# A change to a kernel

A Trainium2 kernel in raw Bass. Each change is traced through the code before it is run; then its result is given, and at the end why.

## The inputs

From the reference program:

~~~python
D_MODEL = 1024
BATCH = 1
SEQ = 1024
DEPTH = 1
DEC_BATCH = 8
DEC_SEQ = 8
PAST_LEN = 2048
PAGE_SIZE = 128
MIX_A = 512
A_GROUPS = 4
A_GW = MIX_A // A_GROUPS
CHUNK = 128
N_HEADS = 8
N_KV = 2
HEAD_DIM = 64
GQA = N_HEADS // N_KV
MIX_B = N_HEADS * HEAD_DIM
WINDOW = 128
IN_COLS = 2 * MIX_A + (N_HEADS + 2 * N_KV) * HEAD_DIM
REL_BUCKETS = 32
REL_MAX_EXACT = REL_BUCKETS // 2
REL_MAX_DIST = 128
N_MEM = 256
MEM_HEADS = 4
MEM_HEAD_DIM = 128
MEM_INNER = MEM_HEADS * MEM_HEAD_DIM
PEER_HEADS = 8
PEER_KEYS = 128
PEER_N = PEER_KEYS * PEER_KEYS
PEER_HALF = 128
PEER_QDIM = 2 * PEER_HALF
PEER_TOPK = 16
PEER_BLOCK = 128
EPS = 1e-6
kernel_name = 'hymba_gmlp_swa_peer_step'
~~~

The reference program's inputs, by name, type and shape:

~~~text
x_prompt: float32 [1, 1024, 1024]
x_sample: float32 [8, 8, 1024]
mem_prompt: float32 [1, 256, 1024]
cache_swa_k: float32 [1, 8, 128, 2, 64]
cache_swa_v: float32 [1, 8, 128, 2, 64]
cache_mem_k: float32 [1, 8, 256, 4, 128]
cache_mem_v: float32 [1, 8, 256, 4, 128]
norm_mix_g: float32 [1, 1024]
w_in: float32 [1, 1024, 1792]
ln_v_g: float32 [1, 512]
ln_v_b: float32 [1, 512]
spatial_w: float32 [1, 4, 128, 128]
spatial_b: float32 [1, 4, 128]
attn_sinks: float32 [1, 8]
rel_bias: float32 [32, 8]
norm_a_out_g: float32 [1, 512]
norm_b_out_g: float32 [1, 512]
w_out: float32 [1, 1024, 1024]
norm_mem_g: float32 [1, 1024]
norm_memsrc_g: float32 [1, 1024]
w_mq: float32 [1, 1024, 512]
w_mk: float32 [1, 1024, 512]
w_mv: float32 [1, 1024, 512]
w_mo: float32 [1, 512, 1024]
norm_ffn_g: float32 [1, 1024]
peer_wq: float32 [1, 1024, 2048]
peer_keys: float32 [1, 8, 2, 128, 128]
peer_u: float32 [1, 16384, 1024]
peer_v: float32 [1, 16384, 1024]
norm_final_g: float32 [1024]
~~~

## The kernel

This version passes the check below. Parts that the changes do not touch are left out, as marked.

~~~python
import numpy as np
import concourse.bass as bass
from concourse import mybir
from concourse.alu_op_type import AluOpType as ALU
F32 = mybir.dt.float32
F32R = mybir.dt.float32r
U32 = mybir.dt.uint32
ACT = mybir.ActivationFunctionType
AX = mybir.AxisListType
D = 1024
DC = D // 128
SEQ, DEC_B, DEC_L = 1024, 8, 8
SAMPLE = DEC_B * DEC_L
T = SEQ + SAMPLE
NT = SEQ // 128
# ... lines 16 to 21 left out
WIN = 128
SKEYS = WIN + DEC_L
NMEM, MH, MD = 256, 4, 128
MW = MH * MD
PH, PK, TOPK = 8, 128, 16
HK = PH * TOPK
NEG = -1e30
GONE = -3.0e38
# ... lines 30 to 60 stand in the diff
                      wsT, wsS, sbias, sbiasS, rel, sinks, w_mq, w_mk, w_mv, w_mo, wq, keysT, u_t, v_w,
                      consts, y, swa_kp, swa_vp, mem_k, mem_v, swa_ks, swa_vs, chunk_v):
    toep_d = nc.dram_tensor("toeplitz_rows", [NH, TOEP], F32).ap()
# ... lines 64 to 70 stand in the diff
    def sb(name, shape, dt=F32):
        size = int(np.prod(shape[1:])) * 4
        at = (cursor[0] + 31) // 32 * 32
        cursor[0] = at + size
        assert cursor[0] <= end, (name, cursor[0] - end)
        return nc.alloc_sbuf_tensor_at(name, shape, dt, offset=at)
# ... lines 77 to 119 left out
    cursor[0] = ab
# ... lines 121 to 130 left out
    cursor[0] = ab
# ... lines 132 to 138 left out
    cursor[0] = next_w
# ... lines 140 to 146 left out
    cursor[0] = at_wmq
# ... lines 148 to 150 left out
    cursor[0] = at_wmk + 4 * MW * 4
    qM = sb("qM", [128, MH, DEC_B * (SAMPLE + DEC_L)])
    assert cursor[0] <= at_mkTc
    cursor[0] = at_mkTc
    PTM = sb("PTM", [128, MH, 2, DEC_B * (SAMPLE + DEC_L)])
    xf = wmk[:, 0:2, :].rearrange("p a (b t) -> p (a b) t", t=128)
    xnc = wmk[:, 2:4, :].rearrange("p a b -> p (a b)")
    cursor[0] = common
    gs = sb("gs", [128, 2, PK, 4 * HALF])
    oneA = sb("oneA", [128, 2, 4, 128], F32R)
    plain = sb("plain", [128, 2, 4, 128])
    oneB = sb("oneB", [128, 2, 4, 2, 128], F32R)
    after_g = cursor[0]
    cursor[0] = common
# ... lines 165 to 176 stand in the diff
    cursor[0] = at_sel
    selT = sb("selT", [128, 3, TD])
# ... lines 179 to 185 left out
    sel = sb("sel", [128, 2, 3, HK])
    gsum = sb("gsum", [128, 2, PH])
    after_small = cursor[0]
# ... lines 189 to 203 stand in the diff
    vr = sb("vr", [128, 2, D])
    act_in = sb("act_in", [128, 2, TD])
    gate_in = sb("gate_in", [128, 2, TD])
    vh0 = sb("vh0", [128, QUAD, D], F32R)
    vl0 = sb("vl0", [128, QUAD, D], F32R)
# ... lines 209 to 235 stand in the diff
        return own_acc[:, t, :] if t < PICKY else acc[:, slot(t), :]
    cursor[0] = common
    yo = sb("yo", [128, 2, D])
    ysq = sb("ysq", [128, D])
    ps = nc.alloc_psum_tensor("ps", [128, 8, 512], F32)
# ... lines 241 to 243 left out
    def sem(name):
        if name not in sems:
            sems[name] = nc.alloc_semaphore(name)
        return sems[name]
    def need(e, name, value):
        if not (isinstance(value, int) and value <= 0):
            e.wait_ge(sem(name), value)
# ... lines 251 to 256 stand in the diff
    def need_again(e, name, value):
        first, had = AGAIN[name]
        e.wait_ge(sem(first), had + value)
# ... lines 260 to 278 left out
    class Drained:
# ... lines 280 to 283 left out
        def mark(self, ins):
# ... lines 285 to 290 stand in the diff
        if name not in SEEN:
            SEEN.append(name)
    def wide(ap, n):
        return ap.unsqueeze(len(ap.shape)).to_broadcast([*ap.shape, n])
    CONSTS_IN = 16 * 3
    def known(t, v):
        return isinstance(t, int) and t == v
    LAST = NT
    def pe_transposes(src, dst, p, done):
        for dc in range(DC):
            i = nc.tensor.transpose(dst[:, dc * 128:dc * 128 + p], src[0:p, dc * 128:(dc + 1) * 128],
                                    ident[0:p, 0:p])
        i.then_inc(sem(done), 1)
    def mm_sum(out, pairs, done=None):
        for k, (lhsT, rhs) in enumerate(pairs):
            i = nc.tensor.matmul(out, lhsT, rhs, start=(k == 0), stop=(k == len(pairs) - 1))
        if done:
            i.then_inc(sem(done), 1)
# ... lines 309 to 316 left out
    def last_projected(m):
        half_, dc = m // DC, m % DC
# ... lines 319 to 322 left out
    def a_pe(e, t, n):
# ... lines 324 to 327 left out
        last = isinstance(t, int) and t == LAST
        first = isinstance(t, int) and t == 0
# ... lines 330 to 427 left out
                e.wait_ge(sem("s_in"), 16)
# ... lines 429 to 478 left out
    def a_act(e, t, n):
        p = width(t)
        if t is not None:
            sample = isinstance(t, int) and t == LAST
            first = isinstance(t, int) and t == 0
            lo, hi = (WIN, 2 * WIN) if first else (0, SKEYS if sample else 2 * WIN)
# ... lines 485 to 541 left out
                e.wait_ge(sem("tokens_ws_in"), 16 * 4)
# ... lines 543 to 578 left out
    def a_dve(e, ch, t, n):
        p = width(t)
        sample = isinstance(t, int) and t == LAST
        first = isinstance(t, int) and t == 0
# ... lines 583 to 594 left out
        if t is not None:
            lo, hi = (WIN, 2 * WIN) if first else (0, SKEYS if sample else 2 * WIN)
# ... lines 597 to 734 left out
        e.wait_ge(sem("tokens_ws_in"), 16 * 4)
# ... lines 736 to 766 left out
            e.wait_ge(sem("m_w_in"), 16 * 2)
# ... lines 768 to 811 left out
    ORD = [0, NT] + list(range(1, NT))
# ... lines 813 to 859 left out
                e.wait_ge(sem("s_in"), 32)
# ... lines 861 to 912 left out
    def b_square(e, m):
        if m <= NT:
# ... lines 915 to 918 left out
            nc.scalar.activation(sq[0:mp, :], xres[0:mp, ORD[m], :], ACT.Square, accum_out=ssq[0:mp, 0:1]).then_inc(sem("b_xssq"), 1)
    def x_square_of(e, c):
# ... lines 921 to 923 left out
        e.drain()
# ... lines 925 to 931 stand in the diff
        if t == NT:
            split_high(e, 0)
# ... lines 934 to 936 left out
        if t is not None:
# ... lines 938 to 940 left out
            if ORD[t] == NT:
                e.wait_ge(sem("s_zero"), 2)
                nc.scalar.activation(own(PTM[:, 2:4, :, :].rearrange("p a b c -> p (a b) c")), own_ps(7), ACT.Copy).then_inc(sem("b_ptA"), 1)
# ... lines 944 to 987 left out
    def x_scaled(e, c):
# ... lines 989 to 991 left out
        nc.vector.tensor_scalar(xnc[0:p, :], xres[0:p, ORD[c], :], rst[0:p, 8:9], None, ALU.mult).then_inc(sem("c_xn"), 1)
    def x_gained(e, c, bank):
# ... lines 994 to 996 left out
        for k in range(2):
            i = nc.vector.tensor_tensor(xf[:, 4 * k:4 * k + 4, 0:p],
                                        ps[:, bank + k, :].rearrange("p (c t) -> p c t", t=128)[:, :, 0:p],
                                        wide(gain[:, 4, 4 * k:4 * k + 4], p), ALU.mult)
        i.then_inc(sem("c_xf"), 1)
# ... lines 1002 to 1008 stand in the diff
            x_gained(e, c, 0)
# ... lines 1010 to 1045 left out
        if t is not None:
            for k in range(2):
                c_ = slice(k * 512, k * 512 + 512)
                e.wait_ge(sem("b_out"), t * 2 + k + 1)
                nc.vector.tensor_tensor(xres[0:p, ORD[t], c_], xres[0:p, ORD[t], c_], ps[0:p, 6 + k, :], ALU.add).then_inc(sem("b_xmid"), 1)
# ... lines 1051 to 1054 left out
    def cols(t):
        return slice(t * 128, t * 128 + width(t))
# ... lines 1057 to 1086 stand in the diff
            n = 3 * c + ch
# ... lines 1088 to 1092 left out
    def picks_transposed(e, t, par):
        p = width(t)
        e.wait_ge(sem("c_sel"), t - PICKY + 1)
        e.wait_ge(sem("keys_sb"), 3 * NQB)
        e.wait_ge(sem("c_selT_turn"), t - PICKY + 1)
# ... lines 1098 to 1146 stand in the diff
    def kept(n):
        s = n % HALF * 4
        return gs[:, n // HALF % 2, :, s:s + 4]
    def gates_high(e, n):
        hf = n // HALF
        e.wait_ge(sem("c_g"), n + 1)
        if n % HALF == 0 and hf >= 2:
            e.wait_ge(sem(f"gates_out_{hf % 2}"), hf // 2 * 16)
        nc.scalar.activation(kept(n), quad_gates(n, 0), ACT.Copy).then_inc(sem("c_ghi"), 1)
    def operand_high(e, n):
        e.wait_ge(sem("c_plain"), n + 1)
        need(e, "c_g", n - 1)
        for k in range(4):
            tok = slice(4 * n + k, 4 * n + k + 1)
            i = nc.scalar.activation(oneB[:, n % 2, k, 0, :], plain[:, n % 2, k, :], ACT.Copy, scale=gh[:, tok].bitcast(F32))
        i.then_inc(sem("c_high"), 1)
    def picks_kept(e, t):
        p = width(t)
        e.wait_ge(sem("c_selt"), t - PICKY + 1)
        nc.scalar.activation(selT[:, :, dense_cols(t)], ps[:, 6, 0:384].rearrange("p (a b) -> p a b", a=3)[:, :, 0:p],
                             ACT.Copy).then_inc(sem("c_selT"), 1)
        e.wait_ge(sem("c_selT"), t - PICKY + 1)
        e.sem_inc(sem("c_selT_turn"), 1)
    def operand_next(e, n):
        if n + 2 < QUADS:
# ... lines 1172 to 1202 stand in the diff
            if PICKY + 1 <= t <= NT and j == PICK - 1:
                picks_kept(e, t - 1)
            if g == PICKED:
                picks_kept(e, NT)
                nc.scalar.activation(gh[:], selT[:, 2, :], ACT.Copy).then_inc(sem("gh_ready"), 1)
# ... lines 1208 to 1223 stand in the diff
        ch.wait()
# ... lines 1225 to 1236 left out
    def picks(e, ch, t, between):
# ... lines 1238 to 1251 left out
        nc.vector.tensor_tensor(g2, top[0:p, :, :], top[0:p, :, 0:1].to_broadcast([p, PH, TOPK]), ALU.subtract).then_inc(sem("c_cen"), 1)
# ... lines 1253 to 1263 left out
        if t < PICKY:
# ... lines 1265 to 1272 stand in the diff
        p = width(t)
# ... lines 1274 to 1277 left out
        ch(nc.vector.tensor_tensor(g2, g2, wide(gsum[0:p, 1, :], TOPK), ALU.mult))
# ... lines 1279 to 1285 stand in the diff
            if q < 2:
# ... lines 1287 to 1290 left out
        e.wait_ge(sem("keys_sb"), 3 * NQB)
# ... lines 1292 to 1296 left out
        e.wait_ge(sem("c_selT"), DT)
# ... lines 1298 to 1300 left out
        def operands(n):
            need(e, "c_g", n - 1)
# ... lines 1303 to 1335 stand in the diff
            else:
# ... lines 1337 to 1359 stand in the diff
        e.wait_ge(sem(f"v_in_{b % 2}"), (b // 2 + 1) * 16)
# ... lines 1361 to 1367 stand in the diff
        e.wait_ge(sem("gated"), b + 1)
        nc.scalar.activation(wboth(par, j)[:, 0:TD], act_in[:, b % 2, :], ACT.Copy).then_inc(sem("w_hi"), 1)
    def o_act(e):
        for b in range(QUAD, PK):
            expert_high(e, b)
        for i, t in enumerate(Y_ORDER):
# ... lines 1374 to 1448 stand in the diff
        if i == 0:
            need_again(e, "final_gain_in", 16)
        e.wait_ge(sem("y_rstd"), i + 1)
        if i >= 2:
            e.wait_ge(sem(f"y_out_{i % 2}"), i // 2 * 16)
# ... lines 1454 to 1491 stand in the diff
        def _(pool):
# ... lines 1493 to 1518 left out
            split_low(pool, 0)
# ... lines 1520 to 1526 stand in the diff
            a_act(act, None, None)
# ... lines 1528 to 1577 left out
        def _(sp):
            def load(dst, src, name):
                sp.dma_start(dst, src).then_inc(again(name), 16)
# ... lines 1581 to 1624 left out
            sp.wait_ge(sem("a_xmid"), (NT + 1) * 2)
            sp.wait_ge(sem("m_xn"), 2)
# ... lines 1627 to 1629 left out
            sp.wait_ge(sem("m_kv"), 4)
            load(mem_k.rearrange("(m p) c -> p m c", p=128), mkv[:, :, 0, :], "mem_out")
            load(mem_v.rearrange("(m p) c -> p m c", p=128), mkv[:, :, 1, :], "mem_out")
            def block_in(g):
                if g >= 2:
                    sp.wait_ge(sem("u_lo"), g - 1)
# ... lines 1636 to 1642 stand in the diff
                if t == NT:
# ... lines 1644 to 1650 stand in the diff
                    halves = QUADS // HALF
# ... lines 1652 to 1668 stand in the diff
                return hid_own.rearrange("(b a t) o -> b a (t o)", a=128, t=SP_T)[b]
            for g in range(NB):
                if g + 2 < NB:
                    block_in(g + 2)
                if g == NB - 1:
# ... lines 1674 to 1693 stand in the diff
                sp.wait_ge(sem("y_scaled"), i + 1)
                load(y[t * 128:t * 128 + width(t), :], yo[0:width(t), i % 2, :], f"y_out_{i % 2}")
            sp.wait_ge(sem("y_out_0"), (NT // 2 + 1) * 16)
            sp.wait_ge(sem("y_out_1"), NT // 2 * 16)
            for name in SEEN:
                sp.wait_ge(sem(name), 3 * (NT + 1))
# ... lines 1700 to 1723 left out
def laid_out(inp):
# ... lines 1725 to 1736 left out
    return dict(
# ... lines 1738 to 1750 left out
        u_t=l0["peer_u"].reshape(PK, PK, DC, 128).transpose(3, 1, 2, 0).reshape(128, PK, D),
# ... lines 1752 to 1769 left out
~~~

## The check

Each version is built for the chip and then run in the instruction-level simulator with its race detector on. The run must end, and the outputs must be finite and agree with the reference within bounds. A version can fail by a data race, a semaphore race, a deadlock, NaN or inf, wrong values, a read of memory that it has not written, or a refusal by the build. The simulator fills memory that was never written with NaN and refuses most reads of bytes that still belong to an earlier tile.

## Change 1, to the kernel above

~~~diff
--- before.py
+++ after.py
@@ -30,31 +30,61 @@
 EPS = 1e-6
 BUCKETS = 32
 TOEP = 384
-TG = [(0, 364), (364, 364), (728, 360)]
-NG = len(TG)
-NQB = 2 * PH
-NB = NQB + PK
-SELECT0 = NQB + 2
-PICK = 5
-PICKED = SELECT0 + PICK * (NT + 1)
-GATE0 = PICKED + 2
-PICKY = 2
+PICKY = 4
 SP_T = 128 * PICKY
 DSEQ, TD = SEQ - SP_T, T - SP_T
 DT = NT + 1 - PICKY
+OWN_CHUNKS = [(0, SP_T)]
+DENSE_CHUNKS = [(SP_T, TD // 2), (SP_T + TD // 2, TD // 2)]
+NG = len(OWN_CHUNKS) + len(DENSE_CHUNKS)
+NQB = 2 * PH
+OWN0, DENSE0 = NQB, NQB + PK
+NB = DENSE0 + PK
+SELECT0 = NQB + 2
+PICK = 11
+EXP_AT = 8
+PICKED = SELECT0 + PICK * (NT + 1)
+GATE0 = PICKED + 3
 QUADS = TD // 4
-ROWS = 4
-FIRST_ROWS = 6
-GATE1 = GATE0 + QUADS // 4
+QUADS_EACH = 2
+GATE1 = GATE0 + QUADS // QUADS_EACH
 HALF = 16
 QUAD = 4
-TURN = GATE1 + 3
+TURN = GATE1 + 8
+EARLY = [TURN, TURN + 1, TURN + 10, TURN + 11]
 NQUAD = PK // QUAD
-OGRP = 2 * DT
-O_BANKS = 7
-LAST_BANKS = 6
+ACTS = 32
+ROW_LAG = 4
+OWN_READY = DENSE0 + 4
+FIRST_ROWS = OWN_READY + 12
+KEPT_BANKS = 6
+OUT = [(NT, 0, None), (4, 0, 0), (4, 1, 1), (NT, 1, None), (5, 0, 2), (7, 0, None), (5, 1, 3), (6, 0, 4), (7, 1, None), (6, 1, 5)]
+OGRP = len(OUT)
+EACH = [k for k in range(OGRP) if OUT[k][2] is None]
 C_ID, C_FLIP, C_TRIL, C_BD, C_IOTA, C_OH, C_MASK, C_ROW = 0, 128, 256, 384, 448, 576, 960, 1344
 C_W = C_ROW + SAMPLE
+def chunks(g):
+    return OWN_CHUNKS + DENSE_CHUNKS if g < OWN0 else OWN_CHUNKS if g < DENSE0 else DENSE_CHUNKS
+def first(g):
+    return min(g, OWN0) * NG + max(0, min(g, DENSE0) - OWN0) * len(OWN_CHUNKS) + max(0, g - DENSE0) * len(DENSE_CHUNKS)
+def quads_of(g):
+    return [n for n in range((g - GATE0) * QUADS_EACH, (g - GATE0 + 1) * QUADS_EACH) if 0 <= n < QUADS]
+def rows_due(g):
+    if g < FIRST_ROWS:
+        return 0
+    early = min(g, GATE1 + 6) - FIRST_ROWS + 1
+    late = max(0, min(g, NB - 4) - GATE1 - 6)
+    return early + late * 5 // 2
+ROWS1 = rows_due(NB)
+def rows_due_out(qd, k):
+    return min(PICKY * HK, ROWS1 + (qd * OGRP + k + 1) * (PICKY * HK - ROWS1) // ((NQUAD - 2) * OGRP))
+ROWS0 = GATE1 + 7 - FIRST_ROWS
+ROW_SLOT = [i % 4 if i < ROWS0 else i % 8 if i < ROWS1 else i % 8 + (4 if i % 8 >= 4 else 0) for i in range(PICKY * HK)]
+ROW_LANE = [k if k < 4 else 4 + k % 4 for k in ROW_SLOT]
+def lane_count(i):
+    return sum(1 for j in range(i + 1) if ROW_LANE[j] == ROW_LANE[i])
+def slot_before(i):
+    return max([j for j in range(i) if ROW_LANE[j] == ROW_LANE[i]], default=-1)
 def width(t):
     return SAMPLE if isinstance(t, int) and t == NT else 128
 def hymba_step_kernel(nc, x, mem, kTc, vc, mkTc, mvc, swa_k_old, swa_v_old, gains, rows, final, w_in, w_out,
@@ -64,7 +94,7 @@
     x3_d = nc.dram_tensor("x_before_peer", [T, D], F32).ap()
     hid_d = nc.dram_tensor("hidden_after_gelu", [PK, 128, TD], F32).ap()
     hid_own = nc.dram_tensor("hidden_of_own_tokens", [PK * 128 * SP_T, 1], F32).ap()
-    gates_d = nc.dram_tensor("gates", [QUADS // HALF, 128, PK, 4 * HALF], F32).ap()
+    gates_d = nc.dram_tensor("gates", [PK, 128, TD], F32).ap()
     base0 = nc.sbuf_base
     end = nc.sbuf_usable_end
     cursor = [base0]
@@ -165,12 +195,17 @@
     skey = sb("skey", [128, NT + 2, 2 * PH, PK])
     assert cursor[0] <= after_g
     cursor[0] = after_g
-    xh = sb("xh", [128, DC, T], F32R)
-    xl = sb("xl", [128, DC, T], F32R)
+    xoh = sb("xoh", [128, DC, SP_T], F32R)
+    at_xol = cursor[0]
+    xol = sb("xol", [128, DC, SP_T], F32R)
+    at_xd = cursor[0]
+    xdh = sb("xdh", [128, DC, TD], F32R)
+    xdl = sb("xdl", [128, DC, TD], F32R)
     after_x = cursor[0]
     ur = sb("ur", [128, 2, D])
     uh = sb("uh", [128, 2, D], F32R)
     ul = sb("ul", [128, 2, D], F32R)
+    at_hid = cursor[0]
     hid = sb("hid", [128, 2, T])
     at_sel = cursor[0]
     kys = sb("kys", [128, 2 * PH, PK])
@@ -189,15 +224,15 @@
     cursor[0] = at_v16
     gh = sb("gh", [128, TD], F32R)
     assert cursor[0] <= after_small
-    cursor[0] = base0 + 31
+    cursor[0] = after_small
+    picked = sb("picked", [128, PICKY, HK])
+    where = sb("where", [128, PICKY, 2, HK], U32)
+    assert cursor[0] <= end
     cst_at = (base0 + 31) // 32 * 32
     cursor[0] = cst_at + 4 * C_OH
-    picked = sb("picked", [128, PICKY, 3, HK])
+    own_act = sb("own_act", [128, PICKY, HK])
     assert cursor[0] <= cst_at + 4 * C_ROW
-    cursor[0] = cst_at + 4 * C_OH
-    where = sb("where", [128, PICKY, 3, HK], U32)
     cursor[0] = cst_at + 4 * C_FLIP
-    own_act = sb("own_act", [128, PICKY, HK])
     own_row = sb("own_row", [128, 8])
     assert cursor[0] <= cst_at + 4 * C_IOTA
     cursor[0] = common
@@ -209,27 +244,36 @@
     w0a = sb("w0a", [128, 2, 2 * TD], F32R)
     fgain = sb("fgain", [128, D])
     stack = sb("stack", [128, SAMPLE])
+    at_rows_b = cursor[0]
+    rows_b = sb("rows_b", [128, 4, D])
+    assert cursor[0] <= after_g
+    cursor[0] = at_rows_b
+    vl1 = sb("vl1", [128, QUAD, D], F32R)
+    cursor[0] = after_g
+    rows_a = sb("rows_a", [128, 4, D])
+    assert cursor[0] <= at_xol
+    cursor[0] = at_xol
     own_acc = sb("own_acc", [128, PICKY, D])
-    assert cursor[0] <= after_g
-    cursor[0] = after_g
+    assert cursor[0] <= at_xd
+    cursor[0] = at_xd
     vh1 = sb("vh1", [128, QUAD, D], F32R)
-    vl1 = sb("vl1", [128, QUAD, D], F32R)
     w1 = sb("w1", [128, QUAD, 2 * TD], F32R)
-    rows_a = sb("rows_a", [128, ROWS // 2, D])
     assert cursor[0] <= after_x
     cursor[0] = after_x
     acc = sb("acc", [128, DT, D])
-    rows_b = sb("rows_b", [128, ROWS // 2, D])
-    assert cursor[0] >= at_sel
+    rows_c = sb("rows_c", [128, 3, D])
+    assert at_hid <= cursor[0] <= at_sel
+    cursor[0] = at_sel
     w0b = sb("w0b", [128, 2, 2 * TD], F32R)
-    assert cursor[0] <= end
+    row_d = sb("row_d", [128, D])
+    assert cursor[0] <= after_small
     vh, vl = (vh0, vh1), (vl0, vl1)
     def wboth(par, j):
         return w1[:, j, :] if par else (w0a, w0b)[j // 2][:, j % 2, :]
     def row_slot(i):
-        return (rows_a, rows_b)[i % ROWS // 2][:, i % 2, :]
-    O_ORDER = [NT] + list(range(PICKY, NT))
-    Y_ORDER = [0, 1, 2, 3, NT, 4, 5, 6, 7]
+        part, k = divmod(ROW_SLOT[i], 4)
+        return rows_a[:, k, :] if part == 0 else rows_b[:, k, :] if part == 1 else rows_c[:, k, :] if k < 3 else row_d[:, :]
+    Y_ORDER = [0, 1, 2, 3, 4, 5, 7, 6, NT]
     def slot(t):
         return 0 if t == NT else t - PICKY + 1
     def whole(t):
@@ -251,6 +295,7 @@
     AGAIN = {
         "mem_in_0": ("const_in", 48), "mem_in_1": ("w_in_0", 16), "v_new_out": ("toep_moved", 32), "s_vnew": ("rows_in", 64),
         "keys_in": ("s_k_in", 32), "final_gain_in": ("w_out_in", 32), "own_acc_in": ("x_in_0", 16),
+        "acc_in_0": ("m_w_in", 32), "acc_in_1": ("s_in", 32), "mem_out": ("w_in_1", 16), "x3_out": ("tokens_ws_in", 64),
     }
     def again(name):
         return sem(AGAIN[name][0] if name in AGAIN else name)
@@ -285,6 +330,10 @@
             pass
         def wait(self):
             self.e.drain()
+    def high_of(t):
+        return xoh[:, :, t * 128:t * 128 + 128] if t < PICKY else xdh[:, :, t * 128 - SP_T:t * 128 - SP_T + width(t)]
+    def low_of(t):
+        return xol[:, :, t * 128:t * 128 + 128] if t < PICKY else xdl[:, :, t * 128 - SP_T:t * 128 - SP_T + width(t)]
     SEEN = []
     def seen(e, name):
         e.sem_inc(sem(name), 1)
@@ -925,7 +974,7 @@
         nc.scalar.activation(sq[0:p, :], xres[0:p, ORD[c], :], ACT.Square, accum_out=ssq[0:p, 8:9]).then_inc(sem("c_xssq"), 1)
     def x_high(e, c):
         e.wait_ge(sem("c_xf"), c + 1)
-        nc.scalar.activation(xh[:, :, cols(ORD[c])], xf[:, :, 0:width(ORD[c])], ACT.Copy).then_inc(sem("xh_ready"), 1)
+        nc.scalar.activation(high_of(ORD[c]), xf[:, :, 0:width(ORD[c])], ACT.Copy).then_inc(sem("xh_ready"), 1)
     def b_act(e, t, q, x, c):
         if t is not None and t >= 1:
             x_square_of(e, t - 1)
@@ -1002,7 +1051,7 @@
     def x_low(e, c):
         p = width(ORD[c])
         e.wait_ge(sem("xh_ready"), c + 1)
-        nc.vector.tensor_tensor(xl[:, :, cols(ORD[c])], xf[:, :, 0:p], xh[:, :, cols(ORD[c])].bitcast(F32),
+        nc.vector.tensor_tensor(low_of(ORD[c]), xf[:, :, 0:p], high_of(ORD[c]).bitcast(F32),
                                 ALU.subtract).then_inc(sem("xl_ready"), 1)
     def b_dve(e, ch, t, q, x, c):
         if c is not None:
@@ -1057,30 +1106,33 @@
     def dense_cols(t):
         return slice((t - PICKY) * 128, (t - PICKY) * 128 + width(t))
     def h_bank(g, k):
-        return (g * NG + k) % 4
-    def hidden_block(e, g, like, quads=None):
-        par = like % 2
+        return (first(g) + k) % 4
+    def hidden_block(e, g):
+        par = g % 2
+        quads = quads_of(g)
         e.wait_ge(sem("u_hi"), g + 1)
         e.wait_ge(sem("u_lo"), g + 1)
-        for k, (o, w) in enumerate(TG):
-            need(e, "gelu", g * NG + k - 3)
-            if known(g, 0):
+        steps = len(chunks(g)) * 3 * DC
+        for k, (o, w) in enumerate(chunks(g)):
+            need(e, "gelu", first(g) + k - 3)
+            if g == 0:
                 if k == 0:
                     e.wait_ge(sem("c_xf"), NT)
                 if k == 1:
                     x_transposes(e, NT, 6)
                 e.wait_ge(sem("xl_ready"), max(ORD.index(t) for t in range(o // 128, (o + w + 127) // 128)) + 1)
+            hi, lo, o = (xoh, xol, o) if o < SP_T else (xdh, xdl, o - SP_T)
             parts = [(a[:, par, dc * 128:(dc + 1) * 128], b[:, dc, o:o + w])
-                     for dc in range(DC) for a, b in ((uh, xh), (uh, xl), (ul, xh))]
+                     for dc in range(DC) for a, b in ((uh, hi), (uh, lo), (ul, hi))]
             for m, (lhsT, rhs) in enumerate(parts):
-                i = nc.tensor.matmul(ps[:, h_bank(like, k), 0:w], lhsT, rhs, start=(m == 0), stop=(m == len(parts) - 1))
+                i = nc.tensor.matmul(ps[:, h_bank(g, k), 0:w], lhsT, rhs, start=(m == 0), stop=(m == len(parts) - 1))
                 if m == len(parts) - 1:
                     i.then_inc(sem("hidden"), 1)
-                if quads is not None and (k * len(parts) + m) % 18 == 17:
-                    q = (k * len(parts) + m) // 18
-                    gate_quad(e, quads + q, q)
+                done = k * len(parts) + m + 1
+                if quads and done % (steps // QUADS_EACH) == 0:
+                    gate_quad(e, quads[done // (steps // QUADS_EACH) - 1])
     def key_scores(e, c):
-        e.wait_ge(sem("gelu"), (c + 1) * NG)
+        e.wait_ge(sem("gelu"), first(c + 1))
         if c == 0:
             need_again(e, "keys_in", 16)
         for ch in range(3):
@@ -1098,49 +1150,32 @@
         for k in range(3):
             i = nc.tensor.transpose(ps[:, 6, k * 128:k * 128 + p], sel[0:p, par, k, :], ident[0:p, 0:p])
         i.then_inc(sem("c_selt"), 1)
-    def gate_quad(e, n, q):
+    def gate_quad(e, n):
+        q = n % 2
         e.wait_ge(sem("c_high"), n + 1)
         e.wait_ge(sem("c_low"), n + 1)
-        if isinstance(n, int) and n < 2:
+        e.wait_ge(sem("c_one"), n + 1)
+        if n < 2:
             e.wait_ge(sem("c_selT"), DT)
         else:
             e.wait_ge(sem("c_free"), n - 1)
         for k in range(4):
-            i = nc.tensor.matmul(ps[:, 4 + 2 * (q % 2) + k // 2, (k % 2) * 256:(k % 2) * 256 + 256], oneA[:, q % 2, k, :],
-                                 oneB[:, q % 2, k, :, :].rearrange("p a b -> p (a b)"), start=True, stop=True)
+            i = nc.tensor.matmul(ps[:, 4 + 2 * q + k // 2, (k % 2) * 256:(k % 2) * 256 + 256], oneA[:, q, k, :],
+                                 oneB[:, q, k, :, :].rearrange("p a b -> p (a b)"), start=True, stop=True)
         i.then_inc(sem("c_g"), 1)
     def h_pe(e):
-        for g in range(SELECT0):
-            hidden_block(e, g, g)
+        for g in range(NB):
+            hidden_block(e, g)
             if 0 < g <= NQB:
                 key_scores(e, g - 1)
-        def picking(t, like):
-            for j in range(PICK):
-                hidden_block(e, SELECT0 + t * PICK + j, SELECT0 + like * PICK + j)
-            if like >= PICKY + 1:
-                picks_transposed(e, t - 1, (like - 1) % 2)
-        for t in range(PICKY + 1):
-            picking(t, t)
-        with e.Fori(PICKY + 1, NT - 1, 4) as t:
-            for k in range(4):
-                picking(t + k, PICKY + 1 + k)
-        for t in range(NT - 1, NT + 1):
-            picking(t, t)
-        hidden_block(e, PICKED, PICKED)
-        picks_transposed(e, NT, NT % 2)
-        hidden_block(e, PICKED + 1, PICKED + 1)
-        def gating(t, blocks):
-            for j in range(blocks):
-                hidden_block(e, GATE0 + t * 8 + j, GATE0 + j, t * 32 + j * 4)
-        gating(0, 8)
-        with e.Fori(1, QUADS // 32) as t:
-            gating(t, 8)
-        gating(QUADS // 32, QUADS % 32 // 4)
-        for g in range(GATE1, NB):
-            hidden_block(e, g, g)
+            t, j = divmod(g - SELECT0, PICK)
+            if PICKY + 1 <= t <= NT and j == PICK - 1:
+                picks_transposed(e, t - 1, (t - 1) % 2)
+            if g == PICKED:
+                picks_transposed(e, NT, NT % 2)
     def split_high(e, g):
         e.wait_ge(sem(f"u_in_{g % 2}"), (g // 2 + 1) * 16)
-        need(e, "hidden", (g - 1) * NG)
+        need(e, "hidden", first(g - 1) if g >= 2 else 0)
         nc.scalar.activation(uh[:, g % 2, :], ur[:, g % 2, :], ACT.Copy).then_inc(sem("u_hi"), 1)
     def quad_gates(n, part):
         return ps[:, 4 + 2 * (n % 2):6 + 2 * (n % 2), :].rearrange("p b (t s j) -> p s j (b t)", t=2, s=2)[:, part, :, :]
@@ -1172,31 +1207,38 @@
             operand_high(e, n + 2)
     def gates_out(e, hf):
         e.wait_ge(sem("c_free"), (hf + 1) * HALF)
-        e.dma_start(gates_d[hf], gs[:, hf % 2, :, :]).then_inc(sem(f"gates_out_{hf % 2}"), 16)
+        e.dma_start(gates_d[:, :, hf * 4 * HALF:(hf + 1) * 4 * HALF].rearrange("b p t -> p b t"),
+                    gs[:, hf % 2, :, :]).then_inc(sem(f"gates_out_{hf % 2}"), 16)
     def h_act(e):
         e.sem_inc(sem("c_selT_turn"), 1)
         for g in range(NB):
-            for k, (o, w) in enumerate(TG):
-                e.wait_ge(sem("hidden"), g * NG + k + 1)
+            quads = quads_of(g)
+            for k, (o, w) in enumerate(chunks(g)):
                 if k == 0 and g >= 2:
                     if g - 2 < NQB:
                         e.wait_ge(sem("keys_mm"), (g - 1) * 3)
                     else:
-                        e.wait_ge(sem(f"hid_out_{g % 2}"), (g - NQB) // 2 * 32)
-                if GATE0 <= g < GATE1:
-                    gates_high(e, (g - GATE0) * 4 + k)
-                    operand_next(e, (g - GATE0) * 4 + k)
+                        e.wait_ge(sem(f"hid_out_{g % 2}"), (g - NQB) // 2 * 16)
+                last = k == len(chunks(g)) - 1
+                if quads and last and g < DENSE0:
+                    gates_high(e, quads[0])
+                    operand_next(e, quads[0])
+                e.wait_ge(sem("hidden"), first(g) + k + 1)
+                if last and g + 2 < NB:
+                    split_high(e, g + 2)
                 nc.scalar.activation(hid[:, g % 2, o:o + w], ps[:, h_bank(g, k), 0:w],
                                      ACT.Copy if g < NQB else ACT.Gelu_apprx_tanh).then_inc(sem("gelu"), 1)
-                if k == 0 and GATE0 + 4 <= g <= GATE1 and (g - GATE0) % 4 == 0:
-                    gates_out(e, (g - GATE0) // 4 - 1)
-            if g + 2 < NB:
-                split_high(e, g + 2)
-            if GATE0 <= g < GATE1:
-                gates_high(e, (g - GATE0) * 4 + 3)
-                operand_next(e, (g - GATE0) * 4 + 3)
+                if quads and k == 0 and g >= DENSE0:
+                    gates_high(e, quads[0])
+                    operand_next(e, quads[0])
+            for n in quads[1:]:
+                gates_high(e, n)
+                operand_next(e, n)
+            for n in quads_of(g - 1):
+                if n % HALF == HALF - 1:
+                    gates_out(e, n // HALF)
             t, j = divmod(g - SELECT0, PICK)
-            if 0 <= t <= NT and j == 3:
+            if 0 <= t <= NT and j == EXP_AT:
                 p = width(t)
                 e.wait_ge(sem("c_cen"), t + 1)
                 nc.scalar.activation(sel_of(t, 2), sel_of(t, 2), ACT.Exp).then_inc(sem("c_exp"), 1)
@@ -1208,16 +1250,45 @@
             if g == PICKED + 1:
                 operand_high(e, 0)
                 operand_high(e, 1)
-            if TURN < g <= TURN + QUAD:
-                expert_high(e, g - TURN - 1)
+            if g - 4 in EARLY:
+                expert_high(e, EARLY.index(g - 4))
     def split_low(e, g):
         e.wait_ge(sem("u_hi"), g + 1)
         nc.gpsimd.tensor_tensor(ul[:, g % 2, :], ur[:, g % 2, :], uh[:, g % 2, :].bitcast(F32), ALU.subtract).then_inc(sem("u_lo"), 1)
+    def dense_split_low(e, g):
+        e.wait_ge(sem("u_hi"), g + 1)
+        e.wait_ge(sem("u_lo"), g)
+        nc.vector.tensor_tensor(ul[:, g % 2, :], ur[:, g % 2, :], uh[:, g % 2, :].bitcast(F32), ALU.subtract).then_inc(sem("u_lo"), 1)
+    def operand_low(e, n):
+        e.wait_ge(sem("c_plain"), n + 1)
+        nc.gpsimd.tensor_tensor(oneB[:, n % 2, :, 1, :], plain[:, n % 2, :, :], wide(selT[:, 2, 4 * n:4 * n + 4], 128),
+                                ALU.mult).then_inc(sem("c_low"), 1)
     def h_pool(e):
-        for g in range(2, NB):
-            split_low(e, g)
+        rows = 0
+        for g in range(GATE1):
+            if g == GATE0 - 1:
+                operand_low(e, 0)
+                operand_low(e, 1)
+            for n in quads_of(g):
+                if n + 2 < QUADS:
+                    operand_low(e, n + 2)
+            if g + 2 < DENSE0:
+                split_low(e, g + 2)
+            if g == OWN_READY:
+                e.wait_ge(sem("own_places"), PICKY)
+                for k in range(2):
+                    e.wait_ge(sem(f"hid_out_{k}"), PK // 2 * 16)
+            if OWN_READY <= g:
+                for i in range(3 * (g - OWN_READY), 3 * (g - OWN_READY) + 3):
+                    if i < ACTS:
+                        act_fetched(e, i)
+            while rows < rows_due(g + 2):
+                picked_fetched(e, rows)
+                rows += 1
+        for i in range(rows, PICKY * HK):
+            picked_fetched(e, i)
     def sel_of(t, k):
-        return picked[:, t, k, :] if t < PICKY else sel[0:width(t), t % 2, k, :]
+        return picked[:, t, :] if t < PICKY and k == 2 else sel[0:width(t), t % 2, k, :]
     def top16(ch, out16, idx16, vals, cnt):
         for k in range(cnt):
             nc.vector.max(out16[:, k, 0:8], vals[:, k, :])
@@ -1265,8 +1336,8 @@
             own_places(ch, t)
     def own_places(ch, t):
         block_first = i16f[:, :, :].rearrange("p a b -> p (a b)")
-        ch(nc.vector.scalar_tensor_tensor(block_first, picked[:, t, 1, :], float(PK), picked[:, t, 0, :], op0=ALU.mult, op1=ALU.add))
-        ch(nc.vector.scalar_tensor_tensor(where[:, t, 0, :], picked[:, t, 0, :], float(PK), picked[:, t, 1, :], op0=ALU.mult, op1=ALU.add))
+        ch(nc.vector.scalar_tensor_tensor(block_first, sel_of(t, 1), float(PK), sel_of(t, 0), op0=ALU.mult, op1=ALU.add))
+        ch(nc.vector.scalar_tensor_tensor(where[:, t, 0, :], sel_of(t, 0), float(PK), sel_of(t, 1), op0=ALU.mult, op1=ALU.add))
         ch(nc.vector.tensor_scalar(where[:, t, 1, :], block_first, float(SP_T), own_row[:, 0:1], ALU.mult, ALU.add))
         nc.vector.sem_inc(sem("own_places"), 1)
     def softmaxed(e, ch, t):
@@ -1279,7 +1350,7 @@
         if t >= PICKY:
             e.sem_inc(sem("c_sel"), 1)
     def h_dve(e, ch):
-        e.wait_ge(sem("x3_out"), (NT + 1) * 16)
+        need_again(e, "x3_out", (NT + 1) * 16)
         for n in range(3 * NQB):
             c, q = divmod(n, 3)
             e.wait_ge(sem("keys_mm"), n + 1)
@@ -1303,33 +1374,50 @@
             tok = slice(4 * n, 4 * n + 4)
             if n >= 2:
                 e.wait_ge(sem("c_high"), n - 1)
+                e.wait_ge(sem("c_low"), n - 1)
             nc.vector.tensor_tensor(plain[:, n % 2, :, :], iota.unsqueeze(1).to_broadcast([128, 4, 128]),
                                     wide(selT[:, 1, tok], 128), ALU.is_equal).then_inc(sem("c_plain"), 1)
             nc.vector.tensor_tensor(oneA[:, n % 2, :, :], iota.unsqueeze(1).to_broadcast([128, 4, 128]),
-                                    wide(selT[:, 0, tok], 128), ALU.is_equal)
-            e.wait_ge(sem("c_plain"), n + 1)
-            nc.vector.tensor_tensor(oneB[:, n % 2, :, 1, :], plain[:, n % 2, :, :], wide(selT[:, 2, tok], 128),
-                                    ALU.mult).then_inc(sem("c_low"), 1)
+                                    wide(selT[:, 0, tok], 128), ALU.is_equal).then_inc(sem("c_one"), 1)
         def gates_low(n):
             e.wait_ge(sem("c_ghi"), n + 1)
             nc.vector.tensor_tensor(kept(n), kept(n), quad_gates(n, 1), ALU.add).then_inc(sem("c_free"), 1)
         operands(0)
         operands(1)
-        for n in range(QUADS):
-            if n + 2 < QUADS:
-                operands(n + 2)
-            gates_low(n)
-    def output_quad(e, qd, par):
+        rows = 0
+        for g in range(GATE0, NB):
+            quads = quads_of(g)
+            for n in quads:
+                if n + 2 < QUADS:
+                    operands(n + 2)
+                if n == quads[-1] and DENSE0 <= g + 2 < NB:
+                    dense_split_low(e, g + 2)
+                gates_low(n)
+            if not quads and g + 2 < NB:
+                dense_split_low(e, g + 2)
+            if g - 2 in EARLY:
+                expert_gated(e, EARLY.index(g - 2))
+            if g - 6 in EARLY:
+                expert_low(e, EARLY.index(g - 6))
+            while rows < rows_due(g):
+                row_added(e, rows)
+                rows += 1
+    def output_quad(e, qd):
+        par = qd % 2
         e.wait_ge(sem("v_lo"), (qd + 1) * QUAD)
         e.wait_ge(sem("w_lo"), (qd + 1) * QUAD)
-        for k in range(OGRP):
-            t, h = O_ORDER[k // 2], k % 2
-            ring = LAST_BANKS if known(qd, NQUAD - 1) else O_BANKS
-            if known(qd, 0) and k < O_BANKS:
-                if k == 0:
-                    e.wait_ge(sem("gelu"), NB * NG)
+        if qd == 0:
+            e.wait_ge(sem("gelu"), first(NB))
+            e.wait_ge(sem("c_free"), QUADS)
+        for k, (t, h, bank) in enumerate(OUT):
+            if bank is None:
+                n = qd * len(EACH) + EACH.index(k)
+                j = EACH.index(k)
+                need(e, "added", n - 1 if qd < NQUAD - 1 or j < 2 else (NQUAD - 1) * len(EACH) + EACH[j - 2] + 1)
+                bank = KEPT_BANKS + n % 2
+                opens, closes = True, True
             else:
-                e.wait_ge(sem("added"), qd * OGRP + k - (ring if k >= ring else O_BANKS) + 1)
+                opens, closes = qd == 0, qd == NQUAD - 1
             c = slice(h * 512, (h + 1) * 512)
             if t == NT:
                 parts = [(wboth(par, b)[:, DSEQ:DSEQ + 2 * SAMPLE], v_[par][:, b, c]) for b in range(QUAD) for v_ in (vh, vl)]
@@ -1337,23 +1425,19 @@
                 high, low = (t - PICKY) * 128, TD + SAMPLE + (t - PICKY) * 128
                 parts = [(wboth(par, b)[:, o:o + 128], v_[par][:, b, c])
                          for b in range(QUAD) for o, v_ in ((high, vh), (low, vh), (high, vl))]
-            mm_sum(ps[:, k % ring, :], parts, "output")
-            if known(qd, NQUAD - 1) and k == 5:
-                sample_summed(e)
+            for m, (lhsT, rhs) in enumerate(parts):
+                i = nc.tensor.matmul(ps[:, bank, :], lhsT, rhs, start=(opens and m == 0), stop=(closes and m == len(parts) - 1))
+            i.then_inc(sem("output"), 1)
     def sample_summed(e):
-        e.wait_ge(sem("added"), (NQUAD - 1) * OGRP + 2)
+        e.wait_ge(sem("added"), (NQUAD - 1) * len(EACH) + EACH[-1] + 1)
         e.wait_ge(sem("stacked"), 1)
         for h in range(2):
-            i = nc.tensor.matmul(ps[0:SAMPLE, 6 + h, :], stack[:, :], acc[:, slot(NT), h * 512:(h + 1) * 512], start=True, stop=True)
+            i = nc.tensor.matmul(ps[0:SAMPLE, KEPT_BANKS + h, :], stack[:, :], acc[:, slot(NT), h * 512:(h + 1) * 512], start=True, stop=True)
         i.then_inc(sem("s_sum"), 1)
     def o_pe(e):
-        output_quad(e, 0, 0)
-        output_quad(e, 1, 1)
-        with e.Fori(2, NQUAD - 2, 2) as qd:
-            output_quad(e, qd, 0)
-            output_quad(e, qd + 1, 1)
-        output_quad(e, NQUAD - 2, 0)
-        output_quad(e, NQUAD - 1, 1)
+        for qd in range(NQUAD):
+            output_quad(e, qd)
+        sample_summed(e)
     def expert_high(e, b):
         qd, j = divmod(b, QUAD)
         par = qd % 2
@@ -1361,7 +1445,7 @@
         if b == 0:
             e.wait_ge(sem("c_g"), QUADS)
         if qd == 1 and j == 0:
-            e.wait_ge(sem("hidden"), NB * NG)
+            e.wait_ge(sem("hidden"), first(NB))
         if qd >= 2:
             e.wait_ge(sem("output"), (qd - 1) * OGRP)
         nc.scalar.activation(vh[par][:, j, :], vr[:, b % 2, :], ACT.Copy).then_inc(sem("v_hi"), 1)
@@ -1374,75 +1458,82 @@
             p = width(t)
             if t == NT:
                 e.wait_ge(sem("s_whole"), 2)
+            elif t < PICKY:
+                e.wait_ge(sem("row_used"), (t + 1) * HK)
             else:
-                if t < PICKY:
-                    e.wait_ge(sem("row_used"), (t + 1) * HK)
-                else:
-                    e.wait_ge(sem("added"), (NQUAD - 1) * OGRP + 2 * (t - PICKY) + 4)
+                e.wait_ge(sem("added"), (NQUAD - 1) * len(EACH) + max(k for k in range(OGRP) if OUT[k][0] == t) + 1)
             need(e, "y_rstd", i)
             if i == 0:
                 e.wait_ge(sem("w_lo"), PK)
             nc.scalar.activation(ysq[0:p, :], whole(t)[0:p, :], ACT.Square, accum_out=ssq[0:p, 0:1]).then_inc(sem("y_ssq"), 1)
-    def act_fetched(e, t, c):
+    def act_fetched(e, i):
+        t, c = divmod(i, HK)
+        part = i // ACTS
+        need(e, "row_used", (part - 2) * ACTS + 1 if part >= 2 else 0)
         e.indirect_dma_start(own_act[:, t, c:c + 1], None, hid_own, bass.IndirectOffsetOnAxis(ap=where[:, t, 1, c:c + 1], axis=0),
-                             element_offset=t * 128).then_inc(sem(f"own_act_in_{t}"), 16)
+                             element_offset=t * 128).then_inc(sem(f"own_act_in_{part % 2}"), 16)
     def row_fetched(e, i):
         t, c = divmod(i, HK)
-        need(e, "row_used", i - ROWS + 1)
+        need(e, "row_used", slot_before(i) + 1)
+        if i == ROWS0:
+            for k in range(2):
+                e.wait_ge(sem(f"gates_out_{k}"), (QUADS // HALF + 1 - k) // 2 * 16)
+        if i == ROWS1:
+            e.wait_ge(sem("hidden"), first(NB))
+            for k in range(2):
+                e.wait_ge(sem(f"hid_out_{k}"), PK * 16)
         e.indirect_dma_start(row_slot(i), None, v_w.rearrange("a b d -> (a b) d"),
-                             bass.IndirectOffsetOnAxis(ap=where[:, t, 0, c:c + 1], axis=0)).then_inc(sem(f"row_in_{i % ROWS}"), 16)
-    def rows_pool(e):
-        e.wait_ge(sem("own_places"), PICKY)
-        for k in range(2):
-            e.wait_ge(sem(f"hid_out_{k}"), PK // 2 * 32)
-        for i in range(ROWS):
-            row_fetched(e, i)
-        for c in range(HK):
-            act_fetched(e, 0, c)
-        for i in range(ROWS, PICKY * HK):
-            row_fetched(e, i)
-            if i - ROWS < HK:
-                act_fetched(e, 1, i - ROWS)
+                             bass.IndirectOffsetOnAxis(ap=where[:, t, 0, c:c + 1], axis=0)).then_inc(sem(f"row_in_{ROW_LANE[i]}"), 16)
+    def picked_fetched(e, i):
+        row_fetched(e, i)
+        if i + ACTS < PICKY * HK:
+            act_fetched(e, i + ACTS)
     def o_pool(e, ch):
         for i, t in enumerate(Y_ORDER):
             p = width(t)
             e.wait_ge(sem("y_ssq"), i + 1)
             need(e, "y_scaled", i)
             rsqrt_mean(ch, ssq[0:p, 0:1], rst[0:p, 0:1], 1.0 / D, p, 0, 1).then_inc(sem("y_rstd"), 1)
-    def expert(e, b):
-        qd, j = divmod(b, QUAD)
-        par = qd % 2
+    def expert_gated(e, b):
         e.wait_ge(sem(f"act_in_{b % 2}"), (b // 2 + 1) * 16)
         e.wait_ge(sem(f"gate_in_{b % 2}"), (b // 2 + 1) * 16)
         nc.vector.tensor_tensor(act_in[:, b % 2, :], act_in[:, b % 2, :], gate_in[:, b % 2, :], ALU.mult).then_inc(sem("gated"), 1)
+    def expert_low(e, b):
+        qd, j = divmod(b, QUAD)
+        par = qd % 2
         e.wait_ge(sem("v_hi"), b + 1)
         nc.vector.tensor_tensor(vl[par][:, j, :], vr[:, b % 2, :], vh[par][:, j, :].bitcast(F32), ALU.subtract).then_inc(sem("v_lo"), 1)
         e.wait_ge(sem("w_hi"), b + 1)
         w = wboth(par, j)
         nc.vector.tensor_tensor(w[:, TD:TD + SAMPLE], act_in[:, b % 2, DSEQ:TD], w[:, DSEQ:TD].bitcast(F32), ALU.subtract)
         nc.vector.tensor_tensor(w[:, TD + SAMPLE:2 * TD], act_in[:, b % 2, 0:DSEQ], w[:, 0:DSEQ].bitcast(F32), ALU.subtract).then_inc(sem("w_lo"), 1)
+    def expert(e, b):
+        expert_gated(e, b)
+        expert_low(e, b)
     def summed(e, qd, k):
-        t, h = O_ORDER[k // 2], k % 2
+        t, h, bank = OUT[k]
         c = slice(h * 512, h * 512 + 512)
+        if bank is None:
+            bank = KEPT_BANKS + (qd * len(EACH) + EACH.index(k)) % 2
         e.wait_ge(sem("output"), qd * OGRP + k + 1)
-        if qd == 0 and k in (0, 4, 12):
-            part = (0, 4, 12).index(k)
-            e.wait_ge(sem(f"acc_in_{part}"), 32 if part == 0 else 16)
-        nc.vector.tensor_tensor(acc[:, slot(t), c], acc[:, slot(t), c], ps[:, k % (LAST_BANKS if qd == NQUAD - 1 else O_BANKS), :], ALU.add).then_inc(sem("added"), 1)
+        if qd == 0 and k == EACH[0]:
+            need_again(e, "acc_in_0", 32)
+        if qd == 0 and k == EACH[2]:
+            need_again(e, "acc_in_1", 16)
+        nc.vector.tensor_tensor(acc[:, slot(t), c], acc[:, slot(t), c], ps[:, bank, :], ALU.add).then_inc(sem("added"), 1)
     def row_added(e, i):
         t, c = divmod(i, HK)
-        if c == 0:
-            if t == 0:
-                need_again(e, "own_acc_in", 16)
-            e.wait_ge(sem(f"own_act_in_{t}"), 16 * HK)
-            nc.vector.tensor_tensor(own_act[:, t, :], own_act[:, t, :], picked[:, t, 2, :], ALU.mult)
+        if i == 0:
+            need_again(e, "own_acc_in", 16)
+        if i % ACTS == 0:
+            part = i // ACTS
+            e.wait_ge(sem(f"own_act_in_{part % 2}"), (part // 2 + 1) * ACTS * 16)
+            nc.vector.tensor_tensor(own_act[:, t, c:c + ACTS], own_act[:, t, c:c + ACTS], picked[:, t, c:c + ACTS], ALU.mult)
             e.drain()
-        e.wait_ge(sem(f"row_in_{i % ROWS}"), (i // ROWS + 1) * 16)
+        e.wait_ge(sem(f"row_in_{ROW_LANE[i]}"), lane_count(i) * 16)
         need(e, "row_used", i)
         nc.vector.scalar_tensor_tensor(own_acc[:, t, :], row_slot(i), own_act[:, t, c:c + 1], own_acc[:, t, :],
                                        op0=ALU.mult, op1=ALU.add).then_inc(sem("row_used"), 1)
-    def rows_due(qd, k):
-        return min(PICKY * HK, max(0, (qd - FIRST_ROWS) * OGRP + k + 1) * PICKY * HK // ((NQUAD - 2 - FIRST_ROWS) * OGRP))
     def scaled_out(e, i):
         t = Y_ORDER[i]
         p = width(t)
@@ -1454,38 +1545,29 @@
         nc.vector.scalar_tensor_tensor(yo[0:p, i % 2, :], whole(t)[0:p, :], rst[0:p, 0:1], fgain[0:p, :],
                                        op0=ALU.mult, op1=ALU.mult).then_inc(sem("y_scaled"), 1)
     def o_dve(e):
-        e.wait_ge(sem("c_g"), QUADS)
-        for b in range(QUAD):
-            expert(e, b)
         e.wait_ge(sem("u_lo"), NB)
         nc.vector.memset(acc[SAMPLE:128, slot(NT), :], 0.0)
         nc.vector.tensor_tensor(stack[:, :], ident[:, 0:SAMPLE], ident[:, SAMPLE:128], ALU.add).then_inc(sem("stacked"), 1)
         e.wait_ge(sem("stacked"), 1)
-        cuts = (0, 3, 7, 10, OGRP)
-        rows = 0
+        rows = ROWS1
         for qd in range(NQUAD - 1):
-            for j in range(QUAD):
-                if qd > 0:
-                    expert(e, (qd + 1) * QUAD + j)
-                for k in range(cuts[j], cuts[j + 1]):
+            for k in range(OGRP):
+                if k in (0, 2, 4, 7):
+                    expert(e, (qd + 1) * QUAD + (0, 2, 4, 7).index(k))
+                if k in EACH:
                     summed(e, qd, k)
-                    while rows < rows_due(qd, k):
-                        row_added(e, rows)
-                        rows += 1
-                if qd == 0:
-                    expert(e, QUAD + j)
-        for k in range(2):
+                while rows < rows_due_out(qd, k):
+                    row_added(e, rows)
+                    rows += 1
+        for k in range(OGRP):
             summed(e, NQUAD - 1, k)
-        for i, t in enumerate(Y_ORDER):
-            if t == NT:
-                e.wait_ge(sem("s_sum"), 1)
-                for h in range(2):
-                    nc.vector.tensor_copy(acc[0:SAMPLE, slot(NT), h * 512:(h + 1) * 512], ps[0:SAMPLE, 6 + h, :]).then_inc(sem("s_whole"), 1)
-            else:
-                for h in range(2 if t >= PICKY else 0):
-                    summed(e, NQUAD - 1, 2 * (t - PICKY) + 2 + h)
-            if i >= 1:
-                scaled_out(e, i - 1)
+            if k % 2 == 1 and k // 2 < PICKY:
+                scaled_out(e, k // 2)
+        for i in range(PICKY, NT):
+            scaled_out(e, i)
+        e.wait_ge(sem("s_sum"), 1)
+        for h in range(2):
+            nc.vector.tensor_copy(acc[0:SAMPLE, slot(NT), h * 512:(h + 1) * 512], ps[0:SAMPLE, KEPT_BANKS + h, :]).then_inc(sem("s_whole"), 1)
         scaled_out(e, NT)
     with nc.Block() as block:
         @block.gpsimd
@@ -1520,7 +1602,6 @@
             x_pool(pool, ch, NT)
             split_low(pool, 1)
             h_pool(pool)
-            rows_pool(pool)
             o_pool(pool, ch)
         @block.scalar
         def _(act):
@@ -1636,7 +1717,7 @@
                 if g < NQB:
                     load(ur[:, g % 2, :].rearrange("p (c k) -> p c k", c=DC), wq[:, :, g * 128:(g + 1) * 128], f"u_in_{g % 2}")
                 else:
-                    load(ur[:, g % 2, :], u_t[:, g - NQB, :], f"u_in_{g % 2}")
+                    load(ur[:, g % 2, :], u_t[:, (g - NQB) % PK, :], f"u_in_{g % 2}")
             for i, t in enumerate(ORD):
                 sp.wait_ge(sem("b_xmid"), (i + 1) * 2)
                 load(x3_d[t * 128:t * 128 + width(t), :], xres[0:width(t), t, :], "x3_out")
@@ -1644,7 +1725,7 @@
                     sp.wait_ge(sem("b_pv"), i + 1)
                     block_in(0)
                     block_in(1)
-            sp.wait_ge(sem("mem_out"), 32)
+            need_again(sp, "mem_out", 32)
             load(kys[:], keysT, "keys_in")
             def expert_in(b):
                 if b == 0:
@@ -1652,17 +1733,17 @@
                     sp.wait_ge(sem("c_g"), QUADS)
                     sp.wait_ge(sem("gates_out_0"), (halves + 1) // 2 * 16)
                     sp.wait_ge(sem("gates_out_1"), halves // 2 * 16)
+                    for k in range(2):
+                        sp.wait_ge(sem(f"hid_out_{k}"), (PK + QUAD) // 2 * 16)
                 if b >= 2:
                     sp.wait_ge(sem("v_lo"), b - 1)
                 load(vr[:, b % 2, :], v_w[:, b, :], f"v_in_{b % 2}")
-                if b < 2:
-                    sp.wait_ge(sem(f"hid_out_{b}"), 32)
-                else:
+                if b >= 2:
                     sp.wait_ge(sem("w_lo"), b - 1)
                 load(act_in[:, b % 2, :], hid_d[b], f"act_in_{b % 2}")
                 if b >= 2:
                     sp.wait_ge(sem("gated"), b - 1)
-                load(gate_in[:, b % 2, :].rearrange("p (h t) -> p h t", t=4 * HALF), gates_d[:, :, b, :].rearrange("h p t -> p h t"), f"gate_in_{b % 2}")
+                load(gate_in[:, b % 2, :], gates_d[b], f"gate_in_{b % 2}")
             def acc_in(t, n, part):
                 load(acc[:, slot(t):slot(t) + n, :], x3_d[t * 128:(t + n) * 128, :].rearrange("(t p) d -> p t d", p=128), f"acc_in_{part}")
             def own_hidden(b):
@@ -1674,20 +1755,22 @@
                     sp.wait_ge(sem("u_lo"), NB)
                     load(acc[0:SAMPLE, slot(NT), :], x3_d[SEQ:T, :], "acc_in_0")
                     acc_in(PICKY, 1, 0)
-                if g >= NQB:
-                    sp.wait_ge(sem("gelu"), (g + 1) * NG)
-                    load(hid_d[g - NQB], hid[:, g % 2, SP_T:T], f"hid_out_{g % 2}")
-                    load(own_hidden(g - NQB), hid[:, g % 2, 0:SP_T], f"hid_out_{g % 2}")
-                if TURN <= g < TURN + QUAD:
-                    expert_in(g - TURN)
-                if g == TURN:
+                if g >= OWN0:
+                    sp.wait_ge(sem("gelu"), first(g + 1))
+                    if g < DENSE0:
+                        load(own_hidden(g - OWN0), hid[:, g % 2, 0:SP_T], f"hid_out_{g % 2}")
+                    else:
+                        load(hid_d[g - DENSE0], hid[:, g % 2, SP_T:T], f"hid_out_{g % 2}")
+                if g == DENSE0 + 2:
+                    sp.wait_ge(sem("hidden"), first(DENSE0))
                     load(own_acc[:], x3_d[0:SP_T, :].rearrange("(t p) d -> p t d", p=128), "own_acc_in")
-            sp.wait_ge(sem("hidden"), NB * NG)
-            acc_in(PICKY + 1, 4, 1)
+                if g in EARLY:
+                    expert_in(EARLY.index(g))
+            sp.wait_ge(sem("hidden"), first(NB))
+            acc_in(PICKY + 1, NT - PICKY - 1, 1)
             load(fgain[:], final.partition_broadcast(128), "final_gain_in")
             for k in range(2):
-                sp.wait_ge(sem(f"hid_out_{k}"), PK // 2 * 32)
-            acc_in(PICKY + 5, NT - PICKY - 5, 2)
+                sp.wait_ge(sem(f"hid_out_{k}"), PK * 16)
             for b in range(QUAD, PK):
                 expert_in(b)
             for i, t in enumerate(Y_ORDER):
~~~

### Trace

1. Hunks in order.
   - Constants: PICKY 4, chunk lists, `first`, `rows_due`, lanes.
   - `gates_d` becomes [PK,128,TD].
   - xh/xl split into xoh, xol, xdh, xdl. `picked`, `where`, `own_act`, `own_row` move.
   - rows_a/b/c/d, vl1 and w0b are laid over dead regions.
   - AGAIN gains four names. `high_of`/`low_of` are added.
   - `hidden_block` runs own blocks and then dense ones. `gate_quad` waits on c_one, and low operands move to Pool.
   - ACT, DVE and Pool schedules are rewritten, with early experts.
   - Output keeps PSUM banks 0-5 open; banks 6-7 rotate.
   - The tail and SP loads follow.

2. Numbers. SP_T=512, TD=576, DT=5, OWN0=16, DENSE0=144, NB=272. PICKED=18+99=117, GATE0=120, QUADS=144, GATE1=192, TURN=200. `first(16)`=48, `first(144)`=176, `first(272)`=432. ROWS0=39; ROWS1=39+70*5//2=214.

3. Hidden banks. Is a bank reused before its gelu? Item n uses bank n%4 and waits `need(e, "gelu", first(g) + k - 3)`, so item n-4 is done. Widths 512 and 288 fit a bank. At g=0 chunk 0 waits xl_ready 5 (t=3 has index 4), chunk 1 waits 8, chunk 2 waits 9. All match ORD.

4. uh/ul reuse. `split_high(g+2)` waits hidden `first(g+1)`, which is all of block g. Pool splits to block 143 and DVE from 144. Can u_lo be met by the wrong engine? `e.wait_ge(sem("u_lo"), g)` in `dense_split_low` orders the handover. Block 142: DVE waits u_hi 145, which ACT gives once hidden of block 142 arrives. PE's quad 47 needs c_free 46 only in block 143. No cycle.

5. Gates. In own block 120, 24 products place quads at 12 and 24; in dense block 144 they fall at 24 and 48. PE quad n needs c_high, c_low and c_one at n+1, produced one block before. Could Pool overwrite `oneB` while PE reads quad n-2? `operand_low` waits only c_plain n+1, but DVE's `operands` first does `need(e, "c_g", n - 1)`, so it is ordered. `plain` is protected by `e.wait_ge(sem("c_low"), n - 1)` beside c_high. Operands are SBUF only, legal for Pool.

6. Gate stores. hf runs 0..8; `gates_out(8)` issues in block 192 after c_free 144. Slice hf*64..+64 fills 576 columns, and `gate_in` reads `gates_d[b]` in the same token order. Waits 5*16 and 4*16 match even and odd counts.

7. hid_out counts. One store per block: each parity gets 64 own and 64 dense. ACT at g=144 waits (144-16)//2*16=64*16 before writing hid, so no dense store can help the own-block threshold. At g=271 the wait is 127*16. The full count is PK*16, as used. Early experts read hid_d 0..3 under 66*16, that is, blocks 144-147.

8. Memory overlays, in bytes.
   - rows_b: from common, 17408 + 32768 + 9216 + 4096 + 256 = 63744, then 16384 gives 80128, under 81920. It covers late gs, oneA, plain and oneB. First writer is row 39 (slot 7), after both gates_out totals, which imply all c_g.
   - rows_a: 16384 over xoh. Row 0 comes after Pool's own hid_out waits at g=148, so PE is done with xoh.
   - own_acc over xol: loaded at g=146 after hidden 176.
   - vh1+w1: 34816 within xdh/xdl's 36864, guarded by hidden 432.
   - acc+rows_c: 32768 within 33280 before at_sel. Row 214 waits hidden 432 and both PK*16, covering ul and hid.
   - vl1 over rows_b: DVE's own wait on `stacked` comes after row 213's add and before vl1's first write, and later slots are 8-11.
   - w0b over selT is first written at block 214, after every quad.
   - row_d is first used after row 214.

9. acc over ur. The `acc_in_0` load and the memset wait u_lo 272, which implies u_hi; slots 0 and 1 lie only in ur. Slots 2-4 wait hidden 432. `picked`/`where` have their own 6144 bytes with an assertion. own_row now sits at C_FLIP; its writer and the last FLIP use are left out.

10. Row lanes. Each fetch waits the previous use on its lane: row 4 waits 1; row 40 (slot 0) waits row 36; row 214 (slot 10, lane 6) waits row 206. So one DMA per lane semaphore is in flight, as the Trainium skill's DMA page asks of slots. DVE waits `lane_count(i) * 16`. Pool fetches row g-158 at its step g, and its slot was freed by DVE step g-2. Pool does not stall PE.

11. Activation parts. Several DMAs share own_act_in, but the wait is for the whole part, 512 per part. Part 2 waits row_used 1, after part 0's wait passed; part 3 waits 33. Row 64 carries act 96, and its condition is already reachable. own_act takes 2048 of 3072 bytes. Offsets reach 128*128*512 = 8388608, below 2^24, so the fp32 arithmetic is exact.

12. Picks. For t<4, indices now live in `sel[t%2]`, read by own_places on DVE before the next writer on DVE. Exp at j=8 precedes the transposes at j=10; t=8 gives Exp at block 114 and transposes at 117. c_selT reaches 5. The wait protecting sel at t≥6 is left out.

13. Early experts. SP issues at 200, DVE gates at 202, ACT at 204, DVE low at 206. SP at 210 needs v_lo 1, w_lo 1 and gated 1, all already produced. Each wait points backward.

14. Output PSUM. OUT has six kept banks 0-5; EACH=[0,3,5,8]. Does a start flag wipe another group? Kept banks start only at qd 0 and banks 6-7 hold one group at a time, so zero regions never overlap. Item n waits added n-1, so item n-2 is read. Last quad: j=2 waits 125 and j=3 waits 128, matching added being incremented for every k. Before quad 0, gelu 432 and c_free 144 clear all banks.

15. Tail. `sample_summed` waits added 124+9=133; k=0,3,5,8 are then read, freeing banks 6 and 7. Rows reach 214+298=512 at qd 29. scaled_out(0..3) need row_used and w_lo 128; t=4..7 come after all sums. NT is last, after s_sum, then s_whole 2. The ACT, Pool and DVE chain advances by i without a cycle. Experts in quad qd need output (qd-1)*10, whose added values DVE already gave.

16. AGAIN. Printed waits match bases: tokens_ws_in 64, s_in 32, m_w_in 32. `need_again` replaces the x3_out and mem_out waits. The total of w_in_1 is left out, so 16 cannot be confirmed.

17. Weighing. No printed line yields a fault. The riskiest new access is rows_b, later vl1, over gs and the quad operands; the `if i == ROWS0:` gates_out waits close it, and DVE's own wait on `stacked` closes vl1. Remaining doubt lies in own_row's unseen writer and the w_in_1 base. The forecast is that the version passes.

Verdict before the run: it passes the check (chance of passing: 75 in 100).

### Result

The version passed the check. It also gave the right result on a Trainium2 chip.

## Why change 1 passed

A near version failed with a data race:

~~~text
PsumBankConflict: PSUM bank conflict (core 0): PE WRITE(ps) and the earlier DVE READ(ps) both use PSUM bank 7, partitions 0-31, and nothing orders them: the earlier instruction is DVE instruction #3504 and engine PE is only synchronized with DVE instructions through #3501.
Prior Instruction I-15801 : DVE TensorTensor wait:S[output]>=314 out=[dt.float32@acc_151_set+512:[[5120, 128], [1, 512]]] in=[dt.float32@acc_151_set+512:[[5120, 128], [1, 512]], dt.float32@ps_set+3584:[[4096, 128], [1, 512]]] op=AluOpType.add  update:S[added]++1
[cut]
~~~

From that version to this one:

~~~diff
--- before.py
+++ after.py
@@ -1413,5 +1413,6 @@
             if bank is None:
                 n = qd * len(EACH) + EACH.index(k)
-                need(e, "added", n - 1)
+                j = EACH.index(k)
+                need(e, "added", n - 1 if qd < NQUAD - 1 or j < 2 else (NQUAD - 1) * len(EACH) + EACH[j - 2] + 1)
                 bank = KEPT_BANKS + n % 2
                 opens, closes = True, True
~~~

Banks 6 and 7 are shared by the four groups of `EACH` = [0, 3, 5, 8]: `bank = KEPT_BANKS + n % 2`. The next writer of a bank must follow DVE's read of item n-2. The count for that changes in the last quad. Earlier quads call `summed` only for `k in EACH`, four increments each, so `added` n-1 covers item n-2. For qd 31, `for k in range(OGRP)` also adds the kept banks, so `added` rises for every k.

There j=3 has n = 127 and bank 7. Its predecessor is j=1 (k=3), whose read brings `added` to 124 + 3 + 1 = 128. The line `(NQUAD - 1) * len(EACH) + EACH[j - 2] + 1` gives exactly 128. For j=2 it gives 125, equal to n-1; j<2 looks back to the previous quad, where n-1 is still right.

The near version waited for 126, which k=0 and k=1 already meet. Its message names that pair: the DVE add waits `S[output]>=314`, which is 310 + 3 + 1, so k=3, and reads `ps_set+3584`, 7 × 512, bank 7. PE was writing bank 7, likely for k=8. The message states the rule: nothing ordered the two uses of the bank. The PSUM page likewise forbids two engines in one bank and quadrant at once.

The trace in hindsight. The forecast was right. Step 14 decided it: it computed 125 and 128 and gave the reason, `added` being incremented for every k. The final step ranked the `rows_b` overlay as riskiest instead, while the near run shows the bank-7 wait was a place that did break. Step 8 is false in "later slots are 8-11": from row 214 `ROW_SLOT` gives 0-3 and 8-11; slots 0-3 are `rows_a`, so `vl1` stays safe. Steps 9, 12 and 16 rested partly on left-out lines (the `own_row` writer, the wait guarding `sel`, the `w_in_1` total); the pass settles these doubts for the simulator, and the right result was also seen on the chip.

To carry over. When PSUM banks rotate under a cumulative semaphore and the last round increments it for more items than earlier rounds, recompute each last-round wait from the position of the read that frees the bank.
